# A change to a kernel

A Trainium2 kernel in raw Bass. Each change is traced through the code before it is run; then its result is given, and at the end why.

## The inputs

From the reference program:

~~~python
D_MODEL = 1024
BATCH = 1
SEQ = 256
DEPTH = 2
DA_HEADS = 4
DA_HEAD_DIM = 64
DA_WIDTH = DA_HEADS * 2 * DA_HEAD_DIM
CONV_CH = 512
CONV_WIDTH = 31
SB_HEADS = 8
SB_HEAD_DIM = 64
SB_WIDTH = SB_HEADS * SB_HEAD_DIM
N_BRANCH = 3
Q_BLOCK = 128
ROPE_THETA = 10000.0
MAX_POS_OFFSET = 1024
EPS = 1e-6
NEG_INF = -1e30
IN_SIZES = (DA_WIDTH, DA_WIDTH, DA_WIDTH, 2 * CONV_CH, SB_WIDTH, SB_WIDTH, SB_WIDTH, N_BRANCH * D_MODEL)
IN_COLS = sum(IN_SIZES)
IN_SPLITS = tuple(int(v) for v in np.cumsum(IN_SIZES)[:-1])
N_EXPERTS = 64
TOP_K = 8
N_GROUPS = 8
TOPK_GROUPS = 4
EXPERT_FF = 256
SHARED_FF = 256
ROUTED_SCALE = 2.5
EXPERT_BLOCK = 128
CTX_LEN = 256
GRID_W = 64
N_EVEN = (DEPTH + 1) // 2
N_ODD = DEPTH // 2
M_HEADS = 4
M_HEAD_DIM = D_MODEL // M_HEADS
M_WIDTH = M_HEADS * M_HEAD_DIM
M_CHUNK = 128
M_CONV = 3
P_WINDOWS = (2, 4, 8, 16)
P_GROUPS = len(P_WINDOWS)
P_GROUP_DIM = D_MODEL // P_GROUPS
P_WIDTH = P_GROUPS * P_GROUP_DIM
AB_WIDTH = M_WIDTH + P_WIDTH
def setup_inputs(seed=0):
    out = dict(first_inputs(seed))
    for name, value in second_inputs(seed + 1).items():
        if name != "x":
            out[name + "_2"] = value
    return out
def setup_inputs(seed=0):
    import zlib
    import numpy as np
    out = dict(_drawn_inputs(seed))
    spreads = {}
    factors = {'norm_mix_g': 4.078,
     'qn_g': 5.141,
     'kn_g': 6.735,
     'lam_q1': 4.167,
     'lam_k1': 6.063,
     'subln_g': 4.576,
     'b_dw': 5.315,
     'conv_ln_g': 6.273,
     'conv_ln_b': 8.0,
     'b_proj_b': 5.381,
     'g_pre_2': 3.778,
     'g_post_2': 7.163,
     'ab_mnorm_2': 22.421,
     'ab_pool_scale_2': 8.0,
     'c_sink_2': 64.0,
     'lam_q2': 2.858}
    for name, (base, spread) in spreads.items():
        noise = np.random.default_rng([zlib.crc32(name.encode()), seed]).standard_normal(out[name].shape)
        drawn = base * np.exp(spread * noise) if base else spread * noise
        out[name] = __import__('jax').numpy.asarray(drawn.astype(out[name].dtype))
    for name, factor in factors.items():
        out[name] = (out[name] * factor).astype(out[name].dtype)
    return out
~~~

## The kernel

This version passes the check below. Parts that the changes do not touch are left out, as marked.

~~~python
import math
from contextlib import ExitStack
import numpy as np
import concourse.bass as bass
from concourse import mybir
F32 = mybir.dt.float32
I32 = mybir.dt.int32
U32 = mybir.dt.uint32
ALU = mybir.AluOpType
ACT = mybir.ActivationFunctionType
AX = mybir.AxisListType.X
P = 128
D = 1024
# ... lines 14 to 18 left out
EXPERTS = 64
# ... lines 20 to 24 left out
ORDER = (2, 2, 2, 2, 2, 2, 2, 2, 2, 4, 4, 2, 2, 1, 4, 2, 2, 4, 2, 1, 4, 4, 2, 4, 4)
PASSES = len(ORDER)
# ... lines 27 to 53 left out
def make_consts():
# ... lines 55 to 65 left out
    half = np.zeros((P, P))
# ... lines 67 to 82 left out
    before = np.where(p[:, None] < p[None, :], 0.0, NEG)
# ... lines 84 to 120 left out
        self.sem, self.name, self.table, self.ps, self.n = sem, name, table, ps, 0
# ... lines 122 to 129 left out
    def also(self, *key):
        assert key not in self.table, key
        self.table[key] = (self.sem, self.n)
    def all(self):
        return self.sem, self.n
class Kit:
    def __init__(self, nc, ctx, I, consts, out):
        self.nc, self.ctx, self.I, self.consts, self.out = nc, ctx, I, consts, out
        self.te, self.ac, self.ve, self.gp, self.sp = nc.tensor, nc.scalar, nc.vector, nc.gpsimd, nc.sync
        self.ev, self.ps = {}, {}
        self.pe = Signal(self.sem("matmul_done"), "pe", self.ev, self.ps)
        self.act = Signal(self.sem("act_done"), "act", self.ev, self.ps)
        self.dve = Signal(self.sem("dve_done"), "dve", self.ev, self.ps)
# ... lines 143 to 152 left out
        self.until = [() for _ in range(8)]
        self.rot, self.turn, self.te_seen = list(range(8)), 0, {}
        self.items, self.flat = [], {}
    def sem(self, name):
        return self.ctx.enter_context(self.nc.semaphore(name))
    def sb(self, name, shape):
        return self.ctx.enter_context(self.nc.sbuf_tensor(name, shape, F32))
    def bank(self, *until, only=None):
        if only is None:
            only = self.rot[self.turn % len(self.rot)]
            self.turn += 1
        for key in self.until[only]:
            sem, value = yield key
            if self.te_seen.get(sem.name, 0) < value:
                self.te.wait_ge(sem, value)
                self.te_seen[sem.name] = value
        self.until[only] = until
        return self.banks[only]
# ... lines 171 to 176 left out
        if self.over or (self.need is not None and self.need not in K.ev):
# ... lines 178 to 184 left out
def run(K, programs, lasting=()):
    programs = [Program(g) for g in programs]
    moved = True
    while moved:
        moved = False
        for p in (*programs, *lasting):
            moved = p.go(K) or moved
    stuck = [p.need for p in programs if not p.over]
    assert not stuck, (stuck, [p.need for p in lasting])
# ... lines 194 to 204 left out
    for _ in range(n):
        yield PAUSE
def meet(K, eng, own, name, wait=True):
    K.ev[("end", name, own.name)] = own.all()
    if wait:
        for other in ("pe", "act", "dve", "pool"):
            sem, value = yield ("end", name, other)
            if value > 0 and not (other == "pe" and own.name == "pe"):
                eng.wait_ge(sem, value)
def products(te, o, pairs, first=True, last=True, lax=False):
    for i, (l, r) in enumerate(pairs):
        ins = te.matmul(o, l, r, start=(first and i == 0), stop=(last and i == len(pairs) - 1), skip_group_check=lax)
    return ins
class Arena:
    def __init__(self, K, at=0):
        self.K, self.at = K, at
# ... lines 221 to 230 left out
def memory(K):
    nc, ctx = K.nc, K.ctx
    late = CONST_COLS["band"][0]
    K.cst = K.sb("cst", [P, late + 2048])
    K.cst_place = K.cst[:, late:late + 2048]
    K.ring_t = K.sb("ring", [P, UNITS * UNIT])
    K.xT = K.sb("xT", [P, 8, 512])
    K.hT = K.sb("hT", [P, 4096])
    K.par = K.sb("par", [P, 1010])
    K.by_rank = [K.sb(f"by_rank{l}", [P, EXPERTS])[:, :].bitcast(I32) for l in range(LAYERS)]
    K.ar = K.sb("ar", [P, AR_COLS])
    K.banks = [ctx.enter_context(nc.psum_tensor(f"ps{i}", [P, 512], F32)) for i in range(8)]
    K.wdw = [K.sb(f"wdw{l}", [P, 124]) for l in range(LAYERS)]
    K.pmisc = K.sb("pmisc", [P, P])
    K.cosT, K.sinT = K.sb("cosT", [P, 256]), K.sb("sinT", [P, 256])
    K.landed = [K.sem(f"ring_landed{i}") for i in range(2 * UNITS)]
    K.mod_kept = [nc.dram_tensor(f"mod_kept{i}", (8, D), F32).ap() for i in range(4)]
    K.s_more = [[K.sem(f"more_landed{l}{i}") for i in range(2)] for l in range(LAYERS)]
    K.more = [[Signal(K.sem(f"more_{n}{l}"), n, K.ev, K.ps) for n in ("pe", "act", "dve")] for l in range(LAYERS)]
    K.h = K.hT[:, 0:2048].rearrange("p (k t) -> p k t", k=8)
    K.merged = K.hT[:, 2048:4096].rearrange("p (k t) -> p k t", k=8)
    K.ident, K.ones = C(K, "ident"), C(K, "ones")
# ... lines 253 to 258 left out
    K.craw = col(24).rearrange("p (c k) -> p c k", c=3)
    K.cact = col(24).rearrange("p (c k) -> p c k", c=3)
    K.bmod = [col(48).rearrange("p (j k) -> p j k", j=6) for _ in range(LAYERS)]
    K.bmod2 = [col(24).rearrange("p (j k) -> p j k", j=3) for _ in range(2)]
    K.gmix, K.gffn, K.gpre, K.gpost = [[col(8) for _ in range(2)] for _ in range(4)]
    K.brow = [col(64) for _ in range(LAYERS)]
    K.bgate, K.sink = col(4), col(16)
    K.mods = [col(48).rearrange("p (c j k) -> p c j k", c=1, j=6) for _ in range(LAYERS)]
    K.mods2 = [col(48).rearrange("p (c j k) -> p c j k", c=2, j=3) for _ in range(2)]
    K.neglam, K.sublnS = [[col(1) for _ in range(LAYERS)] for _ in range(2)]
    K.lams, K.lexp = col(4), col(4)
    K.amix, K.affn = [[col(8) for _ in range(LAYERS)] for _ in range(2)]
    K.sc2, K.gt2 = [[col(16).rearrange("p (s k) -> p s k", s=2) for _ in range(2)] for _ in range(2)]
    K.e_x, K.t_x = [[col(MORE) for _ in range(LAYERS)] for _ in range(2)]
    K.e_int = [col(1).bitcast(I32) for _ in range(LAYERS)]
    K.n_int = [col(1).bitcast(I32) for _ in range(LAYERS)]
    K.ctx_st = col(4)
# ... lines 276 to 280 left out
def places(l):
    up = {("wide", 0): (-1, None), ("wide", 1): (-1, None), **{("slot", n): (-1, None) for n in range(5)}}
    down = {(name, 0): (-1, None) for name in ("wide", "x", "consts", "h", "last")}
# ... lines 284 to 300 left out
def ring_plan(K):
    I = K.I
# ... lines 303 to 308 left out
    def half(key, w, q):
# ... lines 310 to 322 left out
    def experts(l):
# ... lines 324 to 390 left out
    K.loads = []
# ... lines 392 to 395 left out
        K.flat[key] = K.ring_t[:, pos * UNIT:(pos + units) * UNIT]
# ... lines 397 to 414 left out
def sp_program(K):
    sp, landed = K.sp, K.landed
    sp.dma_start(K.cst[:, 0:FIRST], K.consts[:, 0:FIRST]).then_inc(K.s_first, 16)
    sp.dma_start(K.xin, K.I["x"][0].rearrange("(i p) d -> p i d", p=P)).then_inc(K.s_x, 16)
    sp.dma_start(K.bmod[0], K.I["b_mod"][0].rearrange("(j p k) -> p j k", j=6, k=8)).then_inc(K.s_part, 16)
    sp.dma_start(K.gmix[0], by_feature(K.I["norm_mix_g"][0])).then_inc(K.s_part, 16)
    counts, expert = [0] * len(landed), {}
    for n, (key, under, parts) in enumerate(K.loads):
        if key[0] == "up" and FIXED <= key[2] < EXPERTS:
            sp.wait_ge(*(yield ("ranked", key[1])))
            expert[key[1:]] = sp.value_load(K.by_rank[key[1]][0:1, key[2]:key[2] + 1], min_val=0, max_val=EXPERTS - 1)
        for event in under:
            sp.wait_ge(*(yield event))
        k = n % len(landed)
        for dst, src in parts:
            if key[0] in ("up", "down") and key[2] < EXPERTS:
                src = expert_weights(K, key[1], expert.get(key[1:], key[2]), *src)
            sp.dma_start(dst, src).then_inc(landed[k], 16)
            counts[k] += 16
        K.ev[("ring", *key)] = (landed[k], counts[k])
    for i in range(2):
        for q in range(2):
            sp.wait_ge(*(yield ("out", i, q)))
        sp.dma_start(K.out[0, i * P:(i + 1) * P, :], K.ay[:, i, :]).then_inc(K.s_out, 16)
    sp.wait_ge(K.s_out, 32)
def start_memory(K):
    arena = Arena(K, 10360)
    K.rows, K.lamrow, K.posi = arena(3, P), arena(8, 64), arena(256)
    K.posf, K.ang, K.rn, K.wrap = [arena(256) for _ in range(4)]
    K.rt0 = arena(2, 1024)
    K.xin = K.hT[:, 0:2048].rearrange("p (i d) -> p i d", i=2)
    I = K.I
    K.misc, at = [], 0
    K.misc_rows = []
# ... lines 449 to 466 left out
    K.n_rows = at
    K.PM = {k: K.pmisc[:, o:o + n] for k, o, n in K.misc}
def act_params(K):
    ac, I = K.ac, K.I
# ... lines 471 to 475 left out
    I = K.I
    K.gp.wait_ge(*(yield ("ring", "mod", 0, 1, 1)))
    def load(dst, src, slow=False):
        K.gp.dma_start(dst, src, allow_slow_non_contiguous=slow).then_inc(K.s_par, 16)
# ... lines 480 to 507 left out
def pe_mod_rows(K, name, l, j, col, only=None):
    te = K.te
# ... lines 510 to 523 left out
    te, rows = K.te, pe_mod_rows(K, "mod", 0, j, first_cond(K))
# ... lines 525 to 549 left out
def act_mod_row(K, l, n):
    parts = early_parts(l) + later_parts(l)
    for q in range(2):
# ... lines 553 to 555 left out
        K.ac.activation(K.rt1[n % 2][:, q * 512:(q + 1) * 512], K.ps[("mod_ps", *parts[n], q)][:, :],
                        ACT.Copy).then_inc(*K.act("mod_row", *parts[n], q))
        yield PAUSE
def pe_mod_later(K, l, n0, n1, bank=None):
    for name, q, j in later_parts(l)[n0:n1]:
        col = first_cond(K) if name == "mod" else (lambda kk: K.cact2[:, kk, :])
        yield from pe_mod_rows(K, name, q, j, col, only=bank)
# ... lines 563 to 566 left out
def pool_mods(K, l, n0, n1):
    gp, parts = K.gp, early_parts(l) + later_parts(l)
    for n in range(n0, min(n1, len(parts))):
# ... lines 570 to 578 left out
        gp.wait_ge(*K.ev["mod_kept", *key])
# ... lines 580 to 582 left out
    ve = K.ve
# ... lines 584 to 603 left out
def act_turned_in(K, c0):
    for i in range(2):
        for k0 in (0, 4):
            K.ac.wait_ge(*(yield ("x_turned", c0, i, k0)))
            K.ac.activation(K.xT[:, k0:k0 + 4, c0 + i * P:c0 + (i + 1) * P],
                            K.ps["x_turned", c0, i, k0][:, :].rearrange("p (k t) -> p k t", k=4),
                            ACT.Copy).then_inc(*K.act("xT0", c0, i, k0))
def act_mod_first(K, j):
    for q in range(2):
        K.ac.wait_ge(*(yield ("mod_ps", "mod", 0, j, q)))
        dst = K.rt0[:, j, :].rearrange("p (k f) -> p f k", k=8)[:, q * 64:(q + 1) * 64, :]
        K.ac.activation(dst, K.ps["mod_ps", "mod", 0, j, q][:, :].rearrange("p (f k) -> p f k", k=8),
                        ACT.Copy).then_inc(*K.act("mod_row", "mod", 0, j, q))
def pe_start(K):
    te = K.te
# ... lines 619 to 626 left out
    ac = K.ac
# ... lines 628 to 646 left out
def pe_tables(K):
    te = K.te
    te.wait_ge(*(yield ("params",)))
    for l in range(LAYERS):
        b = yield from K.bank(("wdw", l))
        te.transpose(b[:, 0:124], K.rows[0:124, l, :],
                     K.ident[0:124, 0:124]).then_inc(*K.pe("wdw_turned", l, ps=b))
    b = yield from K.bank(("misc",))
    te.transpose(b[:, 0:K.n_rows], K.rows[0:K.n_rows, 2, :],
                 K.ident[0:K.n_rows, 0:K.n_rows]).then_inc(*K.pe("misc_turned", ps=b))
def act_tables(K):
    ac = K.ac
# ... lines 659 to 666 left out
def dve_tables(K):
    ve, own = K.ve, K.dve.all
# ... lines 669 to 674 left out
    two_pi, magic, half = 2.0 * math.pi, 1.5 * 2.0 ** 23, 3.1415925
# ... lines 676 to 688 left out
    ve.tensor_scalar(ang, ang, half, -half, ALU.min, ALU.max).then_inc(*K.dve("sin_arg"))
# ... lines 690 to 696 left out
    ve.tensor_scalar(rn, rn, half, -half, ALU.min, ALU.max).then_inc(*K.dve("cos_arg"))
# ... lines 698 to 711 left out
def act_norm_sum(K, tag, c0, n, sq, r, before, table=True):
    ac = K.ac
    if table:
        ac.preload_act_table_set(LN_EXP)
    for k in range(0, 8, 2):
        for key in before(k):
            ac.wait_ge(*(yield key))
        ac.activation(sq[:, k:k + 2, :], K.xT[:, k:k + 2, c0:c0 + n], ACT.Square).then_inc(*K.act("sq", tag, k))
# ... lines 720 to 722 left out
    ac.activation(r, r, ACT.Exp, scale=-0.5).then_inc(*K.act("rstd", tag))
# ... lines 724 to 730 left out
def act_norm(K, tag, c0, n, h, shift, sq, r, before, table=True):
# ... lines 732 to 738 left out
        ins = K.te.matmul(b[:, 0:n], K.ones, sq[:, k, :], start=(k == 0), stop=(k == 7))
    ins.then_inc(*K.pe("norm_sum", tag, ps=b))
def dve_norm(K, tag, c0, n, h, scale, r):
    ve = K.ve
# ... lines 743 to 752 left out
    K.sq8, K.r1 = arena(8, 256), arena(256)
    arena = Arena(K)
    K.qR, K.kR = arena(4, 256), arena(4, 256)
    K.va, K.vc = arena(2, 512), arena(2, 512)
    K.hpad, K.acc = arena(4, 286), arena(4, 256)
    K.qc, K.kc = K.merged[:, 0:4, :], K.merged[:, 4:8, :]
    keep = arena.at
    K.q_raw, K.q_sq, K.q_t1, K.q_r = [[arena(2, 256) for _ in range(2)] for _ in range(4)]
    arena = Arena(K, keep)
    K.oa, K.oc = arena(4, 256), arena(4, 256)
    K.diff = [dict(s=arena(2, 256), a=arena(256), st=arena(8), at=arena(3, P), o=arena(256)) for _ in range(2)]
    K.stick_z, K.stick_e = [[arena(384) for _ in range(2)] for _ in range(2)]
    K.lnm, K.lnr = arena(256), arena(256)
    K.rt1 = [arena(1024) for _ in range(2)]
    K.mcol = [arena(8, 8) for _ in range(6)]
    room = arena(256)
    K.mcol += [room[:, n * 64:(n + 1) * 64].rearrange("p (a b) -> p a b", a=8) for n in range(4)]
    K.cact2 = room.rearrange("p (a b) -> p a b", a=8)
    K.gate_a = K.xT[:, :, 0:256]
    K.ob = K.hpad[:, :, 0:256]
    arena = Arena(K)
    K.f_y, K.sg = [arena(256) for _ in range(3)], arena(8, 256)
# ... lines 775 to 780 left out
        ins = products(te, b[:, c * 256:(c + 1) * 256],
                       [(w[:, kk, c0 + c * P:c0 + (c + 1) * P], h[:, kk, :]) for kk in range(8)])
# ... lines 783 to 852 left out
def act_projections(K, l):
# ... lines 854 to 859 left out
    for i in range(2):
        ac.wait_ge(*(yield ("va_ps", l, i)))
        ac.activation(K.va[:, i, :], K.ps["va_ps", l, i][:, :], ACT.Copy).then_inc(*K.act("va", l, i))
    if l == 0:
        yield from act_tables(K)
    for pr in range(2):
# ... lines 866 to 868 left out
        ac.activation(K.hpad[:, 2 * pr:2 * pr + 2, 30:286],
                      K.ps["ua_ps", l, pr][:, :].rearrange("p (c t) -> p c t", c=2),
                      ACT.Copy).then_inc(*K.act("ua", l, pr))
# ... lines 872 to 876 left out
    for pr in range(2):
        ac.wait_ge(*(yield ("qc_ps", l, pr)))
        ac.activation(K.qc[:, 2 * pr:2 * pr + 2, :], K.ps["qc_ps", l, pr][:, :].rearrange("p (c t) -> p c t", c=2),
                      ACT.Copy).then_inc(*K.act("qc", l, pr))
    yield from act_mod_early(K, l, 1)
    for it in range(4):
# ... lines 883 to 890 left out
        ac.activation(K.q_raw[it % 2], ps, ACT.Copy, scale=gain).then_inc(*K.act("q_raw", l, it))
# ... lines 892 to 896 left out
    for pr in range(2):
        ac.wait_ge(*(yield ("kc_ps", l, pr)))
        ac.activation(K.kc[:, 2 * pr:2 * pr + 2, :], K.ps["kc_ps", l, pr][:, :].rearrange("p (c t) -> p c t", c=2),
                      ACT.Copy).then_inc(*K.act("kc", l, pr))
    for i in range(2):
        ac.wait_ge(*(yield ("vc_ps", l, i)))
        ac.activation(K.vc[:, i, :], K.ps["vc_ps", l, i][:, :], ACT.Copy).then_inc(*K.act("vc", l, i))
    yield from act_mod_early(K, l, 3)
def dve_conv(K, l, n0, n1):
    ve = K.ve
    for n in range(n0, n1):
# ... lines 908 to 912 left out
        else:
            ve.wait_ge(*K.ev["conv", l, n - 4])
# ... lines 915 to 1004 left out
def act_diff(K, l, heads):
    ac, M = K.ac, K.diff[heads[0]]
    s, st, at = M["s"], M["st"], M["at"]
    for hd in heads:
        for i in range(2):
# ... lines 1010 to 1017 left out
            ac.activation(at[:, i:2 * i + 1, :], K.ps["d_turned", l, hd, i][:, 0:w].rearrange("p (k t) -> p k t", k=i + 1),
                          ACT.Copy).then_inc(*K.act("d_at", l, hd, i))
# ... lines 1020 to 1096 left out
def act_stick(K, l):
    ac, z, e = K.ac, K.stick_z, K.stick_e
    for c in range(4):
# ... lines 1100 to 1105 left out
        for u in range(2):
            ac.wait_ge(*K.ev["s_abs", l, c, u])
            ac.activation(e[u], e[u], ACT.Exp, scale=-1.0).then_inc(*K.act("s_exp", l, c, u))
        for u in range(2):
            ac.wait_ge(*K.ev["s_exp", l, c, u])
# ... lines 1111 to 1117 left out
        ac.activation(K.oc[:, c, :], K.ps["s_pv", l, c, 1][:, 0:256], ACT.Copy).then_inc(*K.act("s_oc", l, c))
# ... lines 1119 to 1148 left out
def act_conv(K, l):
# ... lines 1150 to 1152 left out
    ac.activation(K.lnm, K.ps["c_sum", l][:, 0:256], ACT.Copy, scale=1.0 / 512).then_inc(*K.act("c_mean", l))
# ... lines 1154 to 1190 left out
def act_branches(K, l):
    K.ac.wait_ge(*(yield ("rope", l, 3)))
    K.ac.preload_act_table_set(LN_EXP)
    if l == 1:
        for q in range(2):
            K.ac.activation(K.cact2[:, :, q * 16:(q + 1) * 16],
                            K.cact[:, 1 + q, :].unsqueeze(2).to_broadcast([P, 8, 16]), ACT.Copy).then_inc(*K.act())
# ... lines 1198 to 1216 left out
def act_beside(K, l):
    for k in range(8):
        K.ac.wait_ge(*(yield ("gate_a_ps", l, k)))
        K.ac.activation(K.gate_a[:, k, :], K.ps["gate_a_ps", l, k][:, 0:256],
                        ACT.Copy).then_inc(*K.act("gate_a", l, k))
# ... lines 1222 to 1319 left out
def moe_memory(K):
# ... lines 1321 to 1324 left out
    K.slot, K.slot_row = arena(PASSES + 1, 2), arena(PASSES + 1).bitcast(U32)
# ... lines 1326 to 1333 left out
    K.f_s, K.wT = [arena(2, P) for _ in range(2)], [arena(256) for _ in range(2)]
    K.u_b, K.g_b, K.o_b, K.t_b = arena(256), arena(256), arena(1024), arena(256)
    K.more_one, K.more_at, K.more_tok_w = arena(2, 64), arena(2, 2), arena(2, 2, 2)
    K.more_pick = arena(2, 2, 2 * 64)
    K.wbuf = [[arena(2, 2048), arena(2048)], [arena(2, 2048), K.hT[:, 0:2048]]]
    arena = Arena(K, keep)
    K.x_b = arena(8, P)
# ... lines 1341 to 1347 stand in the diff
    K.s_hx, K.s_gather = K.sem("hx_rows_kept"), [K.sem(f"gathered{i}") for i in range(2)]
    K.s_beyond = [K.sem(f"beyond_gathered{l}") for l in range(LAYERS)]
# ... lines 1350 to 1353 left out
    def take(n):
        at[0] += n
# ... lines 1356 to 1361 stand in the diff
    if e < EXPERTS and K.where[l]["down", e][0][0] == "x":
        return K.gate_a[:, 4 * j + 2 * q:4 * j + 2 * q + 2, :]
    return k_major(K.flat["down", l, e], D, 2)[:, j, q * 512:(q + 1) * 512]
def pe_moe_start(K, l):
# ... lines 1366 to 1368 left out
    rb = yield from K.bank(("logits", l), only=7)
# ... lines 1370 to 1377 left out
    for j, bank in enumerate((4, 5)):
        b = yield from K.bank(("shared_g", l, j), only=bank)
        products(te, b[:, 0:256], [(w[:, 0, kk, j * P:(j + 1) * P], h[:, kk, :]) for kk in range(8)])
        if j == 0:
            rb = yield from K.bank(("scores", l), only=6)
            te.wait_ge(*(yield ("logits", l)))
            for i in range(2):
                ins = te.transpose(rb[:, i * 64:(i + 1) * 64], K.t_b[0:64, i * P:(i + 1) * P], K.ident[0:64, 0:64])
# ... lines 1386 to 1389 left out
    for i in range(2):
        for q in range(2):
            b = yield from K.bank(("hx", l, i, q), only=(6, 4, 5)[(2 * i + q) % 3])
            for k in range(4):
                ins = te.transpose(b[:, k * P:(k + 1) * P], h[:, 4 * q + k, i * P:(i + 1) * P], K.ident)
            ins.then_inc(*K.pe("h_turned", l, i, q, ps=b))
    b = yield from K.bank(("places", l), ("counted", l), only=7)
# ... lines 1397 to 1401 left out
                                    for i in range(2)]).then_inc(*K.pe("ranks", l, ps=b))
    w2 = k_major(K.flat["down", l, EXPERTS], D, 2)
# ... lines 1404 to 1414 stand in the diff
            yield from pe_lists_turned(K, l)
    ins.then_inc(*K.pe("shared_down", l))
    K.pe.also("used", "down", l, EXPERTS)
    yield from pe_lists_ranked(K, l)
def pe_first_slots(K, l):
    K.rot, K.turn = [4, 5, 6, 7], 0
# ... lines 1421 to 1425 left out
def pe_lists_turned(K, l):
# ... lines 1427 to 1429 left out
    for i in range(2):
        te.transpose(b[0:64, i * P:(i + 1) * P], K.posm[:, i, :], K.ident)
    for i in range(2):
        ins = te.transpose(b[0:64, (2 + i) * P:(3 + i) * P], K.mk[:, i, :], K.ident)
# ... lines 1434 to 1444 left out
def act_moe_start(K, l):
# ... lines 1446 to 1449 left out
    ac.activation(K.t_b[0:64, :], K.ps["logits_ps", l][0:64, 0:256], ACT.Copy).then_inc(*K.act("logits", l))
# ... lines 1451 to 1456 left out
    for i in range(2):
        for q in range(2):
            ac.wait_ge(*(yield ("h_turned", l, i, q)))
            ac.activation(K.hx[:, i, q * 512:(q + 1) * 512], K.ps["h_turned", l, i, q][:, :],
                          ACT.Copy).then_inc(*K.act("hx", l, i, q))
def dve_moe_start(K, l):
# ... lines 1463 to 1467 left out
    s8, gs, rank, cmp1, cmp2, top8, den = K.s8, K.gs8, K.rank, K.cmp1, K.cmp2, K.top8, K.den
# ... lines 1469 to 1475 left out
    ve.tensor_tensor(gs.rearrange("p i g -> p (i g)"), s8[:, :, 0], s8[:, :, 1], ALU.add).then_inc(*K.dve())
    tri8 = C(K, "tri8").rearrange("p (a b) -> p a b", a=8)
    for i in range(2):
# ... lines 1479 to 1492 left out
        ve.tensor_scalar(gs[:, i, :], rank[:, i, :], 3.5, None, ALU.is_lt).then_inc(*K.dve())
        ve.wait_ge(*own())
        ve.tensor_tensor(mv, bv, ga, ALU.mult).then_inc(*K.dve())
        ve.tensor_scalar(rank[:, i, :], gs[:, i, :], 1.0, 1.0e30, ALU.subtract, ALU.mult).then_inc(*K.dve())
# ... lines 1497 to 1565 left out
def pe_selected(K, l):
    te = K.te
    for q in range(2):
# ... lines 1569 to 1575 left out
        ins.then_inc(*K.pe("x_ps", l, 0, q, ps=b))
def pe_gathered(K, l, p):
    te = K.te
    for q in range(2):
# ... lines 1580 to 1585 left out
        ins.then_inc(*K.pe("x_ps", l, p, q, ps=b))
# ... lines 1587 to 1612 left out
def pe_down(K, l, p):
    te = K.te
    for r, _ in PASS[p]:
        te.wait_ge(*(yield ("ring", "down", l, r)))
    for q in range(2):
# ... lines 1618 to 1624 left out
        ins.then_inc(*K.pe("down", l, p, q, ps=b))
    for r, _ in PASS[p]:
        K.pe.also("used", "down", l, r)
def pe_scatter(K, l, p):
    te = K.te
# ... lines 1630 to 1639 stand in the diff
    te.wait_ge(*(yield ("list_nb", l)))
    by_e = K.nb[0:64, 0:1].to_broadcast([64, P])
    products(te, b[:, 0:64], [(by_e, K.below[0:64, 0:64])])
    products(te, b[:, 64:128], [(by_e, K.upto[0:64, :])]).then_inc(*K.pe("list_sums", l, ps=b))
def pe_list_rows(K, l):
    te = K.te
    b = yield from K.bank(("list_rows", l), only=4)
    te.wait_ge(*(yield ("list_found", l)))
    for n in range(2):
        ins = te.matmul(b[:, n * 64:n * 64 + MORE], K.listed[0:MORE, n, 0:1].to_broadcast([MORE, P]),
                        K.ident[0:MORE, 0:MORE], start=True, stop=True)
    ins.then_inc(*K.pe("list_rows_ps", l, ps=b))
def pe_experts(K, l):
    for p in range(PASSES):
# ... lines 1654 to 1664 left out
        if p + 1 < PASSES:
            yield from pe_gathered(K, l, p + 1)
        if l == 1 and CTX_PASS + 3 <= p < CTX_PASS + 5:
# ... lines 1668 to 1675 stand in the diff
        b = yield from K.bank(("ctx_h", 2 * n + 1))
        for k in (2 * n, 2 * n + 1):
            for i in range(2):
                c = (k % 2) * 256 + i * P
                ins = K.te.transpose(b[:, c:c + P], K.ctx_raw[:, i, k::8], K.ident)
        ins.then_inc(*K.pe("ctx_turned", n, ps=b))
def act_ctx(K, p):
    ac, st = K.ac, K.ctx_st
    if p == CTX_PASS:
        ac.wait_ge(*(yield ("ring", "ctx")))
        ac.wait_ge(*(yield ("used", "down", 1, K.where[1]["ctx_squares"][1])))
# ... lines 1687 to 1711 left out
def act_experts(K, l):
    ac = K.ac
    def gathered(p):
        ac.wait_ge(*(yield ("x_ps", l, p, 0)))
        if p > 0:
            ac.wait_ge(*(yield ("up", l, p - 1)))
        ac.activation(K.x_b[:, 0:4, :], K.ps["x_ps", l, p, 0][:, :].rearrange("p (k s) -> p k s", k=4),
                      ACT.Copy).then_inc(*K.act("x", l, p, 0))
    yield from gathered(0)
    ac.wait_ge(*(yield ("lists_ps", l)))
    ac.activation(K.turned_lists[0:64], K.ps["lists_ps", l][0:64, :].rearrange("p (a n) -> p a n", a=4),
                  ACT.Copy).then_inc(*K.act("lists_turned", l))
    for p in range(PASSES):
# ... lines 1725 to 1727 left out
        ac.activation(K.u_b, K.ps["up", l, p][:, 0:256], ACT.Silu).then_inc(*K.act("silu", l, p))
        if p + 1 < PASSES:
            yield from gathered(p + 1)
# ... lines 1731 to 1737 stand in the diff
    ve, s = K.ve, K.f_s[p % 2]
    posm = K.posm if p < FIXED // 2 else K.posm_r
# ... lines 1740 to 1777 left out
def dve_listing(K, l):
# ... lines 1779 to 1791 left out
    ve.tensor_tensor(K.upto[0:64, :], K.below[0:64, 0:64], K.ident[0:64, 0:64], ALU.add).then_inc(*K.dve("list_nb", l))
# ... lines 1793 to 1830 left out
    ve.tensor_copy(K.t_x[l], ps[:, 64:64 + MORE]).then_inc(*K.dve("list_rows", l))
    ve.wait_ge(*own())
    yield PAUSE
def dve_experts(K, l):
    ve = K.ve
    def gathered(p):
        ve.wait_ge(*(yield ("x_ps", l, p, 1)))
# ... lines 1838 to 1850 left out
    for p in range(PASSES):
# ... lines 1852 to 1855 left out
        if p >= 2:
            ve.wait_ge(*(yield ("scattered", l, p - 2)))
        weights_turned(K, K.dve, p, K.wT[p % 2])
        K.dve.also("w_turned", l, p)
        ve.wait_ge(*(yield ("turned", l, p)))
        if p > 0:
            ve.wait_ge(*(yield ("down", l, p - 1, 1)))
        ve.tensor_copy(K.t_b, K.ps["turned", l, p][:, 0:256]).then_inc(*K.dve("t", l, p))
        if p + 2 < PASSES:
# ... lines 1865 to 1867 left out
        if p + 3 < PASSES:
            yield from dve_select(K, l, p + 3)
        if p + 1 < PASSES:
            yield from gathered(p + 1)
# ... lines 1872 to 1878 stand in the diff
    gp = K.gp
    for i in range(2):
# ... lines 1881 to 1884 left out
    for p in range(1, PASSES):
        gp.wait_ge(*(yield ("slot", l, p)))
        gp.wait_ge(*(yield ("x_ps", l, max(p - 2, 0), 1)))
        fetch_rows(K, p, K.x_g[p % 2]).then_inc(K.s_gather[p % 2], 16)
        K.n_gather[p % 2] += 16
        K.ev["gathered", l, p] = (K.s_gather[p % 2], K.n_gather[p % 2])
# ... lines 1891 to 1895 left out
def sp_load_more(K, l, x):
    sp = K.sp
    e = sp.value_load(K.e_int[l][x:x + 1, 0:1], min_val=0, max_val=EXPERTS - 1)
    a, b = K.wbuf[x % 2]
    for dst, n, k in ((a[:, 0, :], "w1", 8), (a[:, 1, :], "w3", 8), (b, "w2", 2)):
        src = K.I[n][l][bass.ds(e, 1), :, :].rearrange("a (p k) f -> p (a k f)", k=k)
# ... lines 1902 to 1912 stand in the diff
                pe, act, dve = K.more[l]
                for eng in (K.te, K.ac, K.ve, K.gp, K.sp):
                    for sig in (pe, act, dve):
                        if eng is not K.te or sig is not pe:
                            eng.wait_ge(*sig.all())
            if x0 + 4 < MORE:
                chain(x0 + 4)
# ... lines 1920 to 1922 left out
def pe_beyond(K, l, x, landed):
    te, pe, s = K.te, K.more[l][0], K.f_s[0]
    g0, g1, o0, o1 = K.banks[4:8]
# ... lines 1926 to 1946 left out
    for j in range(2):
        ins = te.transpose(g0[:, j * P:(j + 1) * P], K.g_b[:, j::2], K.ident)
    ins.then_inc(*pe("b_turned", l, x))
    te.wait_ge(*(yield ("b_t", l, x)))
    for q, bank in enumerate((o0, o1)):
        for j in range(2):
            for u in range(2):
                w2 = k_major(K.wbuf[u][1], D, 2)
                ins = te.matmul(bank[BOTH[u], :], K.t_b[:, j * P + u * SLOTS:j * P + (u + 1) * SLOTS],
                                w2[:, j, q * 512:(q + 1) * 512], start=(j == 0), stop=(j == 1))
# ... lines 1957 to 1965 stand in the diff
    g0, g1, o0, o1 = K.banks[4:8]
    ac.wait_ge(*(yield ("b_x_ps", l, x, 0)))
    ac.activation(K.x_b[:, 0:4, :], g0[:, :].rearrange("p (k s) -> p k s", k=4), ACT.Copy).then_inc(*act("b_x", l, x, 0))
# ... lines 1969 to 1975 stand in the diff
    choose(K, dve, (K.posm_r, K.tok_w_r[:, :, :, 1], K.e_x[l], K.t_x[l]), x, K.f_s[0])
    dve.also("b_select", l, x)
    ve.wait_ge(*(yield ("b_slot_ps", l, x)))
    slot_rows(K, dve, PASSES, g0[:, 0:2])
    dve.also("b_slot", l, x)
    weights_turned(K, dve, PASSES, K.wT[0])
    ve.wait_ge(*(yield ("b_x_ps", l, x, 1)))
    ve.tensor_copy(K.x_b[:, 4:8, :], o0[:, :].rearrange("p (k s) -> p k s", k=4)).then_inc(*dve("b_x", l, x, 1))
    ve.wait_ge(*(yield ("b_silu", l, x)))
    ve.tensor_tensor(K.g_b, K.u_b, g1[:, 256:512], ALU.mult).then_inc(*dve("b_g", l, x))
# ... lines 1986 to 2017 stand in the diff
    K.yp, K.ym = arena(8, 512), arena(8, 512)
    spare = K.ym.rearrange("p k t -> p (k t)")
# ... lines 2020 to 2024 left out
    K.nM = [arena(512) for _ in range(2)]
    K.acol, K.ecol = arena(4, 2, 4), arena(4, 2, 4)
    keep = arena.at
    K.pad = [arena(2, 272) for _ in range(2)]
    K.lev = [arena(2, 272) for _ in range(2)]
    K.dif = [arena(2, 512) for _ in range(2)]
    K.pool_gate = [arena(512) for _ in range(2)]
# ... lines 2032 to 2091 left out
def act_scan(K):
# ... lines 2093 to 2095 left out
    ac.activation(K.g16[0:16, :], K.ps["g16_ps",][0:16, :], ACT.Copy).then_inc(*K.act("g16"))
# ... lines 2097 to 2102 left out
    for d in range(2):
# ... lines 2104 to 2115 left out
        ac.activation(K.acol[:, :, d, :], ps[:, 0:16].rearrange("p (j h) -> p j h", j=4),
                      ACT.Copy).then_inc(*K.act("acol", d))
# ... lines 2118 to 2210 left out
def act_pools(K):
# ... lines 2212 to 2215 left out
    for g in range(4):
        for c in range(2):
# ... lines 2218 to 2223 left out
            ac.activation(K.pad[n % 2][:, :, 8:264], segments(K.ps["pin_ps", g, c][:, :]),
                          ACT.Copy).then_inc(*K.act("pool_in", g, c))
# ... lines 2226 to 2235 left out
def dve_pools(K):
# ... lines 2237 to 2272 left out
                                    K.pool_gate[c], ALU.mult, ALU.mult).then_inc(*K.dve("yp", g, c))
            yield from step(scan)
# ... lines 2275 to 2281 stand in the diff
    for i in range(2):
        K.gp.memset(K.pad[i], 0.0).then_inc(*K.pool())
# ... lines 2284 to 2316 left out
def pe_outer(K, hd):
# ... lines 2318 to 2329 left out
    for c in range(2):
        b = yield from K.bank(("z_gate", hd, c), only=6 + c)
        for half in range(2):
            cols = slice(half * 256, half * 256 + 256)
            products(te, b[:, cols], [(w[:, kk, c * P:(c + 1) * P], h[:, kk, cols])
                                      for kk in range(8)]).then_inc(*K.pe("z_ps", hd, 2 * c + half, ps=b))
# ... lines 2336 to 2352 left out
def act_tokens(K):
    K.ac.wait_ge(*(yield ("x_back", 1, 4)))
    for i in range(2):
        for k0 in (0, 4):
            dst = K.x_tok[:, i, :].rearrange("p (d k) -> p k d", k=8)[:, k0:k0 + 4, :]
            K.ac.activation(dst, K.ps["x_back", i, k0][:, :].rearrange("p (k t) -> p k t", k=4),
                            ACT.Copy).then_inc(*K.act("x_tok", i, k0))
# ... lines 2360 to 2414 left out
def act_heads(K):
# ... lines 2416 to 2418 left out
    for hd in range(4):
        for n in ("q", "k"):
            for c in range(2):
# ... lines 2422 to 2428 left out
                ac.activation(K.upad[:, :, 1:257], segments(K.ps["m_ps", n, hd, c][:, :]),
                              ACT.Copy).then_inc(*K.act("m_conv", n, hd, c))
        for j in range(4):
# ... lines 2432 to 2434 left out
            ac.activation(K.vaug[:, j, 0:256], K.ps["v_ps", hd, j][:, 0:256], ACT.Copy).then_inc(*K.act("v", hd, j))
# ... lines 2436 to 2713 left out
def act_attention_start(K):
    ac = K.ac
    for n in range(8):
        ac.wait_ge(*(yield ("aq_ps", n)))
        ac.activation(K.aq[:, n, :], K.ps["aq_ps", n][:, 0:256], ACT.Copy).then_inc(*K.act("aq", n))
# ... lines 2719 to 2722 left out
    for a in range(2):
        ac.wait_ge(*(yield ("ak_ps", a)))
        ac.activation(K.ak[:, a, :], K.ps["ak_ps", a][:, :], ACT.Copy).then_inc(*K.act("ak", a))
    for a in range(2):
        ac.wait_ge(*(yield ("a_rope", 8 + a)))
        for u in range(2):
            for half in (0, 64):
                ac.activation(K.akd[half:half + 64, 2 * a + u, :], K.ak[u * 64:u * 64 + 64, a, :],
                              ACT.Copy).then_inc(*K.act())
    K.act.also("akd")
    for j in range(4):
        ac.wait_ge(*(yield ("av_ps", j)))
        ac.activation(K.av[:, j, :], K.ps["av_ps", j][:, 0:256], ACT.Copy).then_inc(*K.act("av", j))
# ... lines 2736 to 2770 left out
def act_gate_z(K):
    ac = K.ac
    for ch in range(8):
# ... lines 2774 to 2779 left out
        ac.activation(K.az[:, ch, :], ps, ACT.Copy).then_inc(*K.act("az_raw", ch))
# ... lines 2781 to 2827 left out
def act_half(K, i):
    ac, M = K.ac, K.head[i]
    s, p, st = M["s"], M["p"], M["st"]
    for ch in range(8):
# ... lines 2832 to 2842 left out
        ac.activation(s[:, 1, :], s[:, 1, :], ACT.Copy, scale=st[:, 5, 1:2]).then_inc(*K.act("a_w", ch, i, 1))
        yield from pause(2)
        for u in range(2):
# ... lines 2846 to 2848 left out
            ac.activation(p[:, u], K.ps["a_turned", ch, i, u][:, :].rearrange("p (k t) -> p k t", k=4),
                          ACT.Copy).then_inc(*K.act("a_p", ch, i, u))
        yield PAUSE
        yield PAUSE
def dve_half(K, i):
# ... lines 2854 to 2857 left out
    for ch in range(8):
# ... lines 2859 to 2864 left out
        for u in range(2):
            ve.wait_ge(*K.ev["a_s", ch, i, u])
# ... lines 2867 to 2963 left out
def pe_layer(K, l):
    yield from pe_projections(K, l)
    yield from pe_branches(K, l)
# ... lines 2967 to 2993 stand in the diff
    yield from pe_about(K)
    yield from pe_attention_start(K)
# ... lines 2996 to 3014 left out
def build(nc, I, consts, out):
    with ExitStack() as ctx:
# ... lines 3017 to 3025 left out
        loads = Program(sp_program(K))
        run(K, [pe_start(K), act_start(K), dve_start(K), pool_params(K)], [loads])
# ... lines 3028 to 3034 stand in the diff
w_proj_a w_dw b_dw conv_ln_g conv_ln_b w_proj_b b_proj_b w_proj_c w_out w_router b_router w1 w3 w2 ws1 ws3 ws2
c_2 ctx_2 c_ctx_2 w_mod_2 b_mod_2 g_pre_2 g_post_2 ab_w_in_2 ab_b_gate_2 ab_conv_2 ab_mnorm_2 ab_pool_w_2
ab_pool_scale_2 ab_w_out_2 c_w_in_2 c_sink_2 c_w_out_2""".split()
def kernel(**inputs):
# ... lines 3039 to 3048 left out
    consts = nc.dram_tensor("in_table", table.shape, F32, kind="ExternalInput").ap()
# ... lines 3050 to 3053 left out
~~~

## The check

Each version is built for the chip and then run in the instruction-level simulator with its race detector on. The run must end, and the outputs must be finite and agree with the reference within bounds. A version can fail by a data race, a semaphore race, a deadlock, NaN or inf, wrong values, a read of memory that it has not written, or a refusal by the build. The simulator fills memory that was never written with NaN and refuses most reads of bytes that still belong to an earlier tile. The race detector takes semaphore waits and drains, with what follows from them, as order. Queue order serves between TensorE's matmuls and transposes, except in the row-tile case below; on another engine it does not order a compute instruction's write after an earlier compute instruction's read, whatever the distance. It also counts as data races, when nothing orders them, two engines on one PSUM bank and 32-partition quadrant, reads included; two matmuls from different row tiles of one tiling mode into one bank and quadrant; and two Pool instructions in which different Q7 cores both read or both write the same 16 partitions, the cores being counted from each operand's start partition. A wait on an engine's compute instruction covers its earlier compute instructions. Most reads of SBUF or PSUM bytes last written under another tensor's name are refused, padding included.

## Change 1, to the kernel above

~~~diff
--- before.py
+++ after.py
@@ -1341,7 +1341,6 @@
     K.gs, K.ss = [K.o_b[:, n:n + 512].rearrange("p (j t) -> p j t", j=2) for n in (0, 512)]
     K.hx = K.hT[:, 2048:4096].rearrange("p (i d) -> p i d", i=2)
     K.x_g = [K.hT[:, 2048:3072], K.hT[:, 3072:4096]]
-    K.y_s = K.hT[:, 0:2048].rearrange("p (i d) -> p i d", i=2)
     K.hx_rows = K.nc.dram_tensor("hx_rows", (256, D), F32).ap()
     K.ctx_raw = K.hT[:, 0:2048].rearrange("p (i d) -> p i d", i=2)
     K.hc = K.gate_a
@@ -1356,6 +1355,10 @@
         return room[:, at[0] - n:at[0]]
     K.nb, K.t1, K.upto = take(1), take(1), take(64)
     K.se, K.nrow, K.over = take(P).rearrange("p (a e) -> p a e", a=2), take(64), take(64)
+def experts_sum(K, k):
+    return K.banks[k // 2][:, k % 2 * 256:k % 2 * 256 + 256]
+def by_features(half, q):
+    return half.rearrange("s (k p) -> s k p", k=8)[:, :, 64 * q:64 * q + 64]
 def weights_up(K, l, e):
     return K.flat["up", l, e][:, 0:2 * UNIT].rearrange("p (m k f) -> p m k f", m=2, k=8)
 def weights_down(K, l, e, j, q):
@@ -1404,11 +1407,11 @@
     te.wait_ge(*(yield ("ring", "down", l, EXPERTS)))
     te.wait_ge(*(yield ("shared_g", l, 1)))
     for n in range(4):
-        i, q = divmod(n, 2)
-        yb = yield from K.bank(only=n)
-        for j in range(2):
-            ins = te.matmul(yb[:, :], K.gs[:, j, i * P:(i + 1) * P], w2[:, j, q * 512:(q + 1) * 512], start=(j == 0),
-                            stop=False, skip_group_check=True)
+        yield from K.bank(only=n)
+        for k in (2 * n, 2 * n + 1):
+            for j in range(2):
+                ins = te.matmul(experts_sum(K, k), w2[:, j, k::8], K.gs[:, j, :], start=(j == 0), stop=False,
+                                skip_group_check=True)
         if n == 1:
             yield from pe_first_slots(K, l)
             yield from pe_selected(K, l)
@@ -1630,10 +1633,13 @@
     te.wait_ge(*(yield ("w_turned", l, p)))
     for q in range(2):
         te.wait_ge(*(yield ("o", l, p, q)))
-        for i in range(2):
-            ins = te.matmul(K.banks[2 * i + q][:, :], K.wT[p % 2][:, i * P:(i + 1) * P], K.o_b[:, q * 512:(q + 1) * 512],
-                            start=False, stop=False, skip_group_check=True)
-    ins.then_inc(*K.pe("scattered", l, p))
+    for k in range(8):
+        ins = te.matmul(experts_sum(K, k), K.o_b[:, k * P:(k + 1) * P], K.wT[p % 2], start=False, stop=False,
+                        skip_group_check=True)
+        if p == PASSES - 1:
+            ins.then_inc(*K.pe("summed", l, k))
+    if p < PASSES - 1:
+        ins.then_inc(*K.pe("scattered", l, p))
 def pe_list_sums(K, l):
     te = K.te
     b = yield from K.bank(("list_summed", l), only=4)
@@ -1668,8 +1674,8 @@
             yield from pe_ctx(K, 2 * (p - CTX_PASS - 3))
         yield from pe_down(K, l, p)
     yield from pe_scatter(K, l, PASSES - 1)
-    K.rot, K.turn = list(range(8)), 0
-    K.until = [(("y", l, 1, b % 2),) if b < 4 else (("res", l, 2 * b - 7),) for b in range(8)]
+    K.rot, K.turn = [4, 5, 6, 7, 0, 1, 2, 3], 0
+    K.until[0:4] = [(("res", l, 2 * b + 1),) for b in range(4)]
 def pe_ctx(K, n0):
     K.te.wait_ge(*(yield ("ctx_normed",)))
     for n in (n0, n0 + 1):
@@ -1731,7 +1737,8 @@
         ac.wait_ge(*(yield ("down", l, p, 0)))
         if p > 0:
             ac.wait_ge(*(yield ("scattered", l, p - 1)))
-        ac.activation(K.o_b[:, 0:512], K.ps["down", l, p, 0][:, :], ACT.Copy).then_inc(*K.act("o", l, p, 0))
+        ac.activation(by_features(K.o_b, 0), K.ps["down", l, p, 0][:, :].rearrange("s (p k) -> s k p", k=8),
+                      ACT.Copy).then_inc(*K.act("o", l, p, 0))
         if l == 1:
             yield from act_ctx(K, p)
 def dve_select(K, l, p):
@@ -1872,7 +1879,8 @@
         ve.wait_ge(*(yield ("down", l, p, 1)))
         if p > 0:
             ve.wait_ge(*(yield ("scattered", l, p - 1)))
-        ve.tensor_copy(K.o_b[:, 512:1024], K.ps["down", l, p, 1][:, :]).then_inc(*K.dve("o", l, p, 1))
+        ve.tensor_copy(by_features(K.o_b, 1), K.ps["down", l, p, 1][:, :].rearrange("s (p k) -> s k p",
+                                                                                    k=8)).then_inc(*K.dve("o", l, p, 1))
         if l == 1:
             yield from dve_ctx(K, p)
 def pool_experts(K, l):
@@ -1902,11 +1910,16 @@
         sp.dma_start(dst, src).then_inc(K.s_more[l][x % 2], 16)
     return K.s_more[l][x % 2], 48 * (x // 2 + 1)
 def more_blocks(K, l):
-    for sig in (K.pe, K.act, K.dve):
-        K.sp.wait_ge(*sig.all())
+    engines = ((K.te, K.pe), (K.ac, K.act), (K.ve, K.dve), (K.gp, K.pool), (K.sp, None))
+    for eng, _ in engines:
+        eng.wait_ge(*K.ev["list_rows", l])
     total = K.nc.values_load(K.n_int[l][0:1, 0:1], min_val=0, max_val=MORE)
     def chain(x0):
         with K.nc.If(total > x0):
+            for eng, own in engines if x0 == 0 else ():
+                for sig in (K.pe, K.act, K.dve, K.pool):
+                    if sig is not K.pe or own is not K.pe:
+                        eng.wait_ge(*sig.all())
             for x in (x0, x0 + 2):
                 landed = [sp_load_more(K, l, x + u) for u in range(2)]
                 run(K, [pe_beyond(K, l, x, landed), act_beyond(K, l, x), dve_beyond(K, l, x), pool_beyond(K, l, x)])
@@ -1957,9 +1970,9 @@
         ins.then_inc(*pe("b_down", l, x, q))
     for q in range(2):
         te.wait_ge(*(yield ("b_o", l, x, q)))
-        for i in range(2):
-            ins = te.matmul(K.banks[2 * i + q][:, :], K.wT[0][:, i * P:(i + 1) * P], K.o_b[:, q * 512:(q + 1) * 512],
-                            start=False, stop=False, skip_group_check=True)
+    for k in range(8):
+        ins = te.matmul(experts_sum(K, k), K.o_b[:, k * P:(k + 1) * P], K.wT[0], start=False, stop=False,
+                        skip_group_check=True)
     ins.then_inc(*pe("b_scattered", l, x))
 def act_beyond(K, l, x):
     ac, act = K.ac, K.more[l][1]
@@ -1969,7 +1982,8 @@
     ac.wait_ge(*(yield ("b_up", l, x)))
     ac.activation(K.u_b, g1[:, 0:256], ACT.Silu).then_inc(*act("b_silu", l, x))
     ac.wait_ge(*(yield ("b_down", l, x, 0)))
-    ac.activation(K.o_b[:, 0:512], o0[:, :], ACT.Copy).then_inc(*act("b_o", l, x, 0))
+    ac.activation(by_features(K.o_b, 0), o0[:, :].rearrange("s (p k) -> s k p", k=8),
+                  ACT.Copy).then_inc(*act("b_o", l, x, 0))
 def dve_beyond(K, l, x):
     ve, dve = K.ve, K.more[l][2]
     g0, g1, o0, o1 = K.banks[4:8]
@@ -1986,32 +2000,16 @@
     ve.wait_ge(*(yield ("b_turned", l, x)))
     ve.tensor_copy(K.t_b, g0[:, 0:256]).then_inc(*dve("b_t", l, x))
     ve.wait_ge(*(yield ("b_down", l, x, 1)))
-    ve.tensor_copy(K.o_b[:, 512:1024], o1[:, :]).then_inc(*dve("b_o", l, x, 1))
+    ve.tensor_copy(by_features(K.o_b, 1), o1[:, :].rearrange("s (p k) -> s k p", k=8)).then_inc(*dve("b_o", l, x, 1))
 def pool_beyond(K, l, x):
     K.gp.wait_ge(*(yield ("b_slot", l, x)))
     fetch_rows(K, PASSES, K.x_g[0]).then_inc(K.s_beyond[l], 16)
     K.ev["b_gathered", l, x] = (K.s_beyond[l], 8 * x + 16)
-def act_sum(K, l):
-    for i in range(2):
-        for q in range(2):
-            K.ac.activation(K.y_s[:, i, q * 512:(q + 1) * 512], K.banks[2 * i + q][:, :],
-                            ACT.Copy).then_inc(*K.act("y", l, i, q))
-    yield from ()
-def pe_sum(K, l):
-    for i in range(2):
-        for q in range(2):
-            K.te.wait_ge(*(yield ("y", l, i, q)))
-        for k in range(8):
-            c = (k % 2) * 256 + i * P
-            ins = K.te.transpose(K.banks[4 + k // 2][:, c:c + P], K.y_s[:, i, k::8], K.ident)
-            if i == 1 and k % 2 == 1:
-                ins.then_inc(*K.pe("y_turned", l, k - 1))
-                K.pe.also("y_turned", l, k)
 def dve_sum(K, l):
     for k in range(8):
-        K.ve.wait_ge(*(yield ("y_turned", l, k)))
-        o, x = K.banks[4 + k // 2][:, (k % 2) * 256:(k % 2) * 256 + 256], K.xT[:, k, 256:512]
-        K.ve.scalar_tensor_tensor(x, o, K.mods[l][:, 0, 5, k:k + 1], x, ALU.mult, ALU.add).then_inc(*K.dve("res", l, k))
+        K.ve.wait_ge(*(yield ("summed", l, k)))
+        x = K.xT[:, k, 256:512]
+        K.ve.scalar_tensor_tensor(x, experts_sum(K, k), K.mods[l][:, 0, 5, k:k + 1], x, ALU.mult, ALU.add).then_inc(*K.dve("res", l, k))
 def second_memory(K):
     K.h2 = K.hT[:, :].rearrange("p (k t) -> p k t", k=8)
     arena = Arena(K)
@@ -2275,7 +2273,7 @@
     while (yield from step(scan)):
         pass
 def pool_pools(K):
-    K.gp.wait_ge(*(yield ("y_turned", 1, 7)))
+    K.gp.wait_ge(*(yield ("x_ps", 1, PASSES - 1, 1)))
     K.gp.wait_ge(*(yield ("ctx_h", 7)))
     K.gp.tensor_copy(K.h2[:, :, 0:256], K.hc).then_inc(*K.pool("ctx_kept"))
     K.gp.wait_ge(*(yield ("h", ("second", 0), 7, 0)))
@@ -2967,27 +2965,23 @@
     yield from pe_merge(K, l)
     yield from pe_moe_start(K, l)
     yield from pe_experts(K, l)
-    yield from meet(K, K.te, K.pe, ("experts", l))
 def act_layer(K, l):
     yield from act_projections(K, l)
     yield from act_branches(K, l)
     yield from act_merge(K, l)
     yield from act_moe_start(K, l)
     yield from act_experts(K, l)
-    yield from meet(K, K.ac, K.act, ("experts", l))
 def dve_layer(K, l):
     yield from dve_projections(K, l)
     yield from dve_branches(K, l)
     yield from dve_merge(K, l)
     yield from dve_moe_start(K, l)
     yield from dve_experts(K, l)
-    yield from meet(K, K.ve, K.dve, ("experts", l))
 def pool_layer(K, l):
     yield from pool_projections(K, l)
     yield from pool_branches(K, l)
     yield from pool_merge(K, l)
     yield from pool_experts(K, l)
-    yield from meet(K, K.gp, K.pool, ("experts", l))
 def pe_second(K):
     yield from pe_pools(K)
     yield from pe_heads(K)
@@ -3028,7 +3022,7 @@
         for l in range(LAYERS):
             run(K, [pe_layer(K, l), act_layer(K, l), dve_layer(K, l), pool_layer(K, l)], [loads])
             more_blocks(K, l)
-            run(K, [pe_sum(K, l), act_sum(K, l), dve_sum(K, l)])
+            run(K, [dve_sum(K, l)])
         run(K, [pe_second(K), act_second(K), dve_second(K), pool_second(K)], [loads])
         assert loads.over, loads.need
 _INS = """x c positions w_mod b_mod norm_mix_g norm_ffn_g w_in qn_g kn_g lam_q1 lam_k1 lam_q2 lam_k2 subln_g
~~~

### Trace

1. The diff, hunk by hunk.
 - `y_s` (hT columns 0:2048) is deleted.
 - New `experts_sum(k)` = bank k//2, columns (k%2)*256 to +256. New `by_features` is a view of `o_b`.
 - `pe_moe_start`: the shared down projection is now feature-major in banks 0 to 3, two chunks a bank.
 - `pe_scatter`: eight matmuls, `o_b` stationary and `wT` moving. The last pass increments `summed` per k instead of `scattered`.
 - `pe_experts`: new `rot`, and `until[0:4]` set to `res` 2b+1.
 - `act_experts` and `dve_experts`: `o_b` is written permuted.
 - `more_blocks`: waits on `list_rows`, with the full waits moved inside the first If.
 - The `beyond` programs get the same permutation and the same scatter.
 - `act_sum` and `pe_sum` are removed; `dve_sum` reads banks 0 to 3 directly after `summed`.
 - `pool_pools` waits on the last `x_ps` instead of `y_turned`.
 - The four `meet` calls are removed, and `run` holds only `dve_sum`.

2. Is the permutation right? The xT layout takes feature k::8, so feature d = 8p+k. Down half q, column c = 8p'+k with p' from 0 to 63, is feature 512q+c, so p = 64q+p'. `by_features` sends it to column k*128+64q+p'. For q=1, c=9: k=1, p'=1, feature 521 = 8*65+1, and column 128+65 is right. `K.o_b[:, k * P:(k + 1) * P]` then yields partitions p for chunk k. The shared side's `w2[:, j, k::8]` has 128 columns of the same features. The layouts agree.

3. Are shapes and operands legal? Scatter: K = slots, M = 128, N = 256 fp32 columns, 1 KiB, inside one bank. `wT[p % 2]` is 256 wide. ACT and DVE read PSUM with a stride of 8 and write SBUF. `scalar_tensor_tensor` has one PSUM tensor input, the limit for a VectorE instruction. This closes.

4. Is `o_b` complete before the scatter reads it? Both `te.wait_ge(*(yield ("o", l, p, q)))` lines run before the k loop. The overwrite at p+1 waits on `scattered` p. For PASSES = 25, p=0..23 increment `scattered`, and p=24 does not. The printed readers use p-1 and p-2, at most 23, so no printed key is left without a producer.

5. Do the written bits survive the shared matmuls? Take n=0: k=0, j=0 starts in columns 0:256 of bank 0, and j=1 adds. Then k=1, j=0 runs with `start=(j == 0)`, true, in columns 256:512 of the same bank. The Trainium skill on PSUM says that a `first_mm` matmul clears the bits of the whole 2 KiB bank on the quadrants it writes, while data stays. The bits of chunk 0 are then clear, and pass 0's scatter, with `start=False`, overwrites chunk 0 instead of adding to it. Chunks 0, 2, 4 and 6 lose the shared expert's output: finite wrong values. `skip_group_check=True` leaves no check of the groups. Whatever else happens, this is a fault for the final comparison.

6. How is the final read ordered against the last scatter? The PE code at p=24 is `for k in range(8): ins = te.matmul(experts_sum(K, k), ...)`, with `ins.then_inc(*K.pe("summed", l, k))` after every k. The DVE code is `K.ve.wait_ge(*(yield ("summed", l, k)))`, then a read of `experts_sum(K, k)`.
 - k=0: PE writes bank 0 columns 0:256, and the semaphore goes from v to v+1. PE then issues k=1 into bank 0 columns 256:512 with no wait in between.
 - DVE at k=0 waits for v+1 and reads bank 0 columns 0:256, all 128 partitions.
 - Question: does anything order that read after matmul k=1, or matmul k=1 after that read? Matmul k=1 increments to v+2, which DVE awaits only for its own k=1. PE waits on no `res` key until a later `K.bank`.
 - Middle: k=4 read against k=5 write, bank 2. Last pair: k=6 read against k=7 write, bank 3. Odd k is clean in its own bank, since both halves are finished by then.

7. Could a barrier stand between the last scatter and `dve_sum`? The `meet` calls at the end of each layer are deleted. `more_blocks` makes DVE wait for `K.ev["list_rows", l]`, a DVE event from the listing, which is no wait on the last scatter. The waits on `sig.all()` stand inside `with K.nc.If(total > x0)`, so with `total` = 0 they do not run. The earlier `pe_sum` incremented only at odd k and gave even and odd k the same value through `also`; that bank-level order is gone. So each even k in layer 0 already has DVE reading a bank and all four quadrants while PE may write them. The check counts this as a data race even at disjoint columns. The Trainium skill's PSUM page says a semaphore guard must go by bank × quadrant, not by address, and that the pair collides.

8. Remaining places. `until[0:4]` waits on `res` 2b+1, the last reader of bank b, before that bank is reused; this closes. `pool_pools` writes h2 over hT after `x_ps` of pass 24, which covers PE's reads of both `x_g` buffers, and `ctx_h` 7 covers `ctx_raw`. With the If taken, the printed waits after each pair of blocks also cover gp. Whether next-layer buffers overlay `o_b` or `wT` during scatters k=2 to 7 depends on arena lines left out, so nothing rests on it.

9. Weighing. Two faults stand: the cleared bits (wrong values, visible at the comparison) and the bank conflict of step 6 (met during the run, at the end of layer 0, wherever the If is not taken). The conflict is unordered by construction, and the fp32 matmul for k=1 follows directly behind k=0, so the DVE read should land beside it. The forecast is a data race reported on a PSUM bank, ahead of any comparison of values.

Verdict before the run: it fails with a data race (chance of passing: 4 in 100).

### Result

The version failed with a data race.

~~~text
PsumBankConflict: PSUM bank conflict (core 0): DVE READ(ps0) and the earlier PE WRITE(ps0) both use PSUM bank 0, partitions 0-31, and nothing orders them: the earlier instruction is PE instruction #2378 and engine DVE is only synchronized with PE instructions through #2377.
Prior Instruction I-6851 :  PE Matmult out=[dt.float32@ps0_set+256:[[512, 128], [1, 256]]] in=[dt.float32@ar_set+2712:[[15976, 128], [1, 256]], dt.float32@ar_set+3864:[[15976, 128], [1, 128]]] start_tensor_calc=False stop_tensor_calc=False tile_size=(128, 128) tile_position=(0, 0)  update:S[matmul_done]++1
Current Instruction I-9849 : DVE TensorScalarPtr wait:S[matmul_done]>=363 out=[dt.float32@xT_set+256:[[4096, 128], [1, 256]]] in=[dt.float32@ps0_set:[[512, 128], [1, 256]], dt.float32@par_set+444:[[1010, 128], [1, 1]], dt.float32@xT_set+256:[[4096, 128], [1, 256]]] op0=AluOpType.mult reverse0=False op1=AluOpType.add reverse1=False apply_transpose=False is_tensor_scalar_addr=False is_scalar_tensor_tensor=True is_tensor_tensor_scan=False negate_second_output=False  update:S[dve_done]++1
~~~

## Trying a fix

Steps 6 and 7 found this: DVE, waiting for `matmul_done` 363, reads ps0 columns 0:256 and knows PE only through #2377; PE #2378 is k=1 writing ps0+256. The `summed` signal must cover a whole bank. Step 5's second `start` is mended too.

~~~diff
--- before.py
+++ after.py
@@ -1411,5 +1411,5 @@
         for k in (2 * n, 2 * n + 1):
             for j in range(2):
-                ins = te.matmul(experts_sum(K, k), w2[:, j, k::8], K.gs[:, j, :], start=(j == 0), stop=False,
+                ins = te.matmul(experts_sum(K, k), w2[:, j, k::8], K.gs[:, j, :], start=(k % 2 == 0 and j == 0), stop=False,
                                 skip_group_check=True)
         if n == 1:
@@ -1637,6 +1637,7 @@
         ins = te.matmul(experts_sum(K, k), K.o_b[:, k * P:(k + 1) * P], K.wT[p % 2], start=False, stop=False,
                         skip_group_check=True)
-        if p == PASSES - 1:
-            ins.then_inc(*K.pe("summed", l, k))
+        if p == PASSES - 1 and k % 2 == 1:
+            ins.then_inc(*K.pe("summed", l, k - 1))
+            K.pe.also("summed", l, k)
     if p < PASSES - 1:
         ins.then_inc(*K.pe("scattered", l, p))
~~~

Both `summed` keys of a bank now name the odd matmul, so DVE reads only finished banks, and `res` 2b+1 guards their reuse. One `start` per bank clears its bits once; the odd chunk's first matmul finds them clear and overwrites, and both chunks keep the shared sum. The event count falls by four per layer, with the keys kept. The main risk is a left-out early write of layer 1 over expert buffers, now that the `meet` calls are gone. Chance of passing: 77 in 100.

The patched version passed the check.

The run confirms that the race is gone and that values agree; the patched version was not run on a chip. The patch cures the fault and keeps direct accumulation. It gives up only DVE's read of an even chunk beside PE's write to the same bank, the conflicting overlap itself. The two hunks ran together, so the `start` hunk was not proven alone. The forecast's early write of layer 1 was a guess at left-out lines.

## Why change 1 failed

The deciding rule is the check's, and the Trainium skill's PSUM page gives it too: order two engines by bank × quadrant, not by address. A chip can be harmed too, where the two accesses overlap in time: that page measures `PSUM_COLLISION` and wrong data even at disjoint columns. Before the change, `act_sum` evacuated banks 0 to 3 behind `meet`, and `pe_sum` signalled banks 4 to 7 only after each bank's last transpose.

The trace in hindsight. Steps 6 and 7 decided it: one increment per k, two chunks per bank, no barrier left outside the If. The message does not name the layer; that the If was not taken is likely, since its waits would have ordered the pair. Step 5's cleared bits are a second fault by the PSUM page, but its wrong values were never seen in a run, since the race stopped the first run and the patched version mends both. Step 8's cover of `x_g` and `ctx_raw` rested partly on left-out lines; the patched version keeps those waits and passed.

To carry over. When a PSUM accumulator is repacked so that two chunks share a bank and quadrants, check that every write there, to either chunk, is ordered before or after the consumer's read. Where both groups are open at once, check too that no later `start` clears the bits of a group that still has to add.
